# A change to a kernel

A Trainium2 kernel in Tile for eight cores. Each change is traced through the code before it is run; then its result is given, and at the end why.

## The inputs

From the reference program:

~~~python
D_MODEL = 2048
BATCH = 1
SEQ = 256
DEPTH = 1
CHUNK = 64
Q_BLOCK = 128
CONV_WIDTH = D_MODEL // 2
CONV_GROUPS = 8
CONV_K = 3
V_DIM = 128
N_HEADS = (D_MODEL - CONV_WIDTH) // V_DIM
QK_NOPE = 128
QK_ROPE = 64
Q_RANK = 768
KV_RANK = 512
ATTN_WIDTH = N_HEADS * V_DIM
MIX_WIDTH = CONV_WIDTH + ATTN_WIDTH
IN_WIDTH = 3 * CONV_WIDTH + Q_RANK + KV_RANK + QK_ROPE
D_FF = 4 * D_MODEL
ROPE_THETA = 10000.0
EPS = 1e-6
NEG_INF = -1e30
kernel_name = "hybrid_conv_mla_sandwich_block"
_drawn_inputs = setup_float32
def setup_float32(seed: int = 0) -> dict:
    key = jax.random.key(0)
    ks = jax.random.split(key, 17)
    def w(k, shape, fan_in):
        return jax.random.normal(k, shape, jnp.float32) * (fan_in ** -0.5)
    def gain(k, n):
        return 1.0 + 0.05 * jax.random.normal(k, (DEPTH, n), jnp.float32)
    return {
        "x": jax.random.normal(ks[0], (BATCH, SEQ, D_MODEL), jnp.float32),
        "pre_mix_g": gain(ks[1], D_MODEL),
        "w_in": w(ks[2], (DEPTH, D_MODEL, IN_WIDTH), D_MODEL),
        "conv_w": w(ks[3], (DEPTH, CONV_K, CONV_WIDTH), CONV_K),
        "q_norm_g": gain(ks[4], Q_RANK),
        "w_uq": w(ks[5], (DEPTH, Q_RANK, N_HEADS * (QK_NOPE + QK_ROPE)), Q_RANK),
        "kv_norm_g": gain(ks[6], KV_RANK),
        "w_ukv": w(ks[7], (DEPTH, KV_RANK, N_HEADS * (QK_NOPE + V_DIM)), KV_RANK),
        "conv_out_g": gain(ks[8], CONV_WIDTH),
        "attn_out_g": gain(ks[9], ATTN_WIDTH),
        "w_o": w(ks[10], (DEPTH, MIX_WIDTH, D_MODEL), MIX_WIDTH),
        "post_mix_g": gain(ks[11], D_MODEL),
        "pre_mlp_g": gain(ks[12], D_MODEL),
        "w_up": w(ks[13], (DEPTH, D_MODEL, D_FF), D_MODEL),
        "w_down": w(ks[14], (DEPTH, D_FF, D_MODEL), D_FF),
        "post_mlp_g": gain(ks[15], D_MODEL),
    }
def setup_float32(seed=0):
    import zlib
    import numpy as np
    out = dict(_drawn_inputs(seed))
    spreads = {}
    factors = {}
    for name, (base, spread) in spreads.items():
        noise = np.random.default_rng([zlib.crc32(name.encode()), seed]).standard_normal(out[name].shape)
        drawn = base * np.exp(spread * noise) if base else spread * noise
        out[name] = __import__('jax').numpy.asarray(drawn.astype(out[name].dtype))
    for name, factor in factors.items():
        out[name] = (out[name] * factor).astype(out[name].dtype)
    return out
def setup_inputs():
    return {k: jnp.asarray(v).astype(jnp.bfloat16) for k, v in setup_float32(0).items()}
~~~

## The kernel

This version passes the check below. Lines that stand in the diff are not repeated here, as marked.

~~~python
import contextlib
import math
import numpy as np
import ml_dtypes
import concourse.bass as bass
from concourse import mybir
BF = mybir.dt.bfloat16
F32 = mybir.dt.float32
ACTF = mybir.ActivationFunctionType
ALU = mybir.AluOpType
AX = mybir.AxisListType
ET = mybir.EngineType
ALL = ("core_a", "core_b", "hbm")
EPS = 1e-6
def input_shard_spec():
    return {
        "conv_w": (None, None, ALL),
        "w_uq": (None, None, ALL),
        "w_ukv": (None, None, ALL),
        "conv_out_g": (None, ALL),
        "attn_out_g": (None, ALL),
        "w_o": (None, None, ALL),
        "post_mix_g": (None, ALL),
        "w_up": (None, None, ALL),
        "w_down": (None, ALL, None),
    }
def _consts():
    lay = {}
    parts = {0: [], 1: []}
    pos = [0, 0]
    def put(g, name, arr):
        r, c = arr.shape
        a = np.zeros((128, c), np.float32)
        a[:r] = arr
        parts[g].append(a)
        lay[name] = (g, pos[g], pos[g] + c, r)
        pos[g] += c
    p = np.arange(256, dtype=np.float32)
    inv = np.power(np.float32(10000.0), -np.arange(0, 64, 2, dtype=np.float32) / np.float32(64.0)).astype(np.float32)
    ang = p[None, :] * inv[:, None]
    cos, sin = np.cos(ang), np.sin(ang)
    cos64 = np.concatenate([cos, cos], 0)
    sin64 = np.concatenate([-sin, sin], 0)
    dup = np.zeros((84, 128), np.float32)
    swp = np.zeros((84, 128), np.float32)
    for j in range(64):
        for h in (0, 64):
            dup[20 + j, h + j] = 1
            swp[20 + (j + 32) % 64, h + j] = 1
    put(0, "dup", dup)
    put(0, "swp", swp)
    put(0, "cosd", np.concatenate([cos64, cos64], 0))
    put(0, "sind", np.concatenate([sin64, sin64], 0))
    sw = np.zeros((128, 135), np.float32)
    for r in range(8):
        for t in range(16):
            sw[16 * r + t, 7 + 8 * t] = 1
    q = np.arange(128)
    put(1, "selw", sw)
    put(1, "sel2", (q[:, None] // 8 == q[None, :] // 8).astype(np.float32))
# ... lines 61 to 68 stand in the diff
        for j in range(2):
            for q in range(84):
# ... lines 71 to 83 stand in the diff
    G8 = [list(range(8))]
    def sync_dep(a, b):
        tc.add_manual_dep(a.ins, b.ins.name, mybir.DependencyInfo(mybir.DependencyClass.Sync, mybir.DependencyReason.DATA), reason="pace")
    with contextlib.ExitStack() as stack:
        sb = stack.enter_context(tc.sbuf_pool(name="sb", bufs=1))
        pp = stack.enter_context(tc.psum_pool(name="ps", bufs=1))
        early = contextlib.ExitStack()
        cur = [early.enter_context(tc.sbuf_pool(name="early", bufs=1))]
        def M(name, shape, dt=BF):
            return sb.tile(shape, dt, name=name)
        def S(name, shape, dt=BF, tag=None):
            return cur[0].tile(shape, dt, name=name, tag=tag or name)
# ... lines 96 to 102 stand in the diff
        yo = M("yo", [128, 8, 64])
        mr_ = [[M(f"mr{h}{j}", [128, 512]) for j in range(4)] for h in range(2)]
        og = M("og", [128, 2, 8, 256])
        recvs = [cg, sg, cvg, *atg, *yg, yo, *mr_[0], *mr_[1], og]
        stack.enter_context(tc.manual_schedule(engines={ET.PE, ET.DVE, ET.Activation, ET.Pool, ET.SP}))
        ident = M("ident", [128, 128])
        grow1 = S("grow1", [16, 128])
        nc.scalar.dma_start(out=grow1[:], in_=ins["pre_mix_g"][0, :].rearrange("(k p) -> k p", p=128))
        nc.scalar.dma_start(out=ident[:], in_=d_id[:, :])
        nc.scalar.preload_act_table_set("natural_log_exp_and_others")
        xs = [S(f"x{h}", [128, 2048]) for h in range(2)]
        for h in range(2):
            for q in range(2):
                nc.sync.dma_start(out=xs[h][:, q * 1024:(q + 1) * 1024], in_=x[0, h * 128:(h + 1) * 128, q * 1024:(q + 1) * 1024])
        pid = nc.sync.partition_id()
        pidv = nc.vector.partition_id()
        chain = []
        def ld(o, i, depth=4):
            d = nc.sync.dma_start(out=o, in_=i)
            if len(chain) >= depth:
                sync_dep(d, chain[-depth])
            chain.append(d)
            return d
        wc = S("wc", [128, 16, 256])
        for q in (3, 0, 1, 2):
# ... lines 128 to 145 stand in the diff
        ld(cb[1][:], d_cb[1][:, :])
        xo = M("xo", [128, 2, 256])
        for h in range(2):
            nc.sync.dma_start(out=xo[:, h, :], in_=x[0, bass.ds(pid * 16 + 128 * h, 16), :].rearrange("t (j f) -> (t j) f", j=8))
        gpr = M("gpr", [8, 256])
        nc.sync.dma_start(out=gpr[:], in_=ins["post_mlp_g"][0, :].rearrange("(j f) -> j f", j=8))
        wup = M("wup", [128, 16, 1024])
# ... lines 153 to 161 stand in the diff
        nc.gpsimd.memset(eps[:], EPS)
        eps2 = M("eps2", [128, 1], F32)
        nc.gpsimd.memset(eps2[:], EPS * EPS)
        zero = M("zero", [128, 1], F32)
        nc.gpsimd.memset(zero[:], 0.0)
        lsc = M("lsc", [128, 1], F32)
        nc.gpsimd.memset(lsc[:], 0.5 * math.log(1.0 / 192.0))
        grow2 = S("grow2", [24, 128])
        nc.gpsimd.memset(grow2[:], 0.0)
        grq = S("grq", [1, 1344])
        nc.gpsimd.memset(grq[:, 1280:1344], 1.0)
        nc.gpsimd.dma_start(out=grq[:, 0:768], in_=ins["q_norm_g"][:, :])
        nc.gpsimd.dma_start(out=grq[:, 768:1280], in_=ins["kv_norm_g"][:, :])
        nc.gpsimd.dma_start(out=grow2[0:16, :], in_=ins["pre_mlp_g"][0, :].rearrange("(k p) -> k p", p=128))
        nc.gpsimd.dma_start(out=grow2[16:18, :], in_=ins["post_mix_g"][0, :].rearrange("(k p) -> k p", p=128))
        nc.gpsimd.dma_start(out=grow2[18:19, :], in_=ins["conv_out_g"][:, :])
        nc.gpsimd.dma_start(out=grow2[19:20, :], in_=ins["attn_out_g"][:, :])
        nc.gpsimd.dma_start(out=grow2[20:23, :], in_=ins["conv_w"][0, :, :])
        identf = M("identf", [128, 128], F32)
        nc.gpsimd.tensor_copy(identf[:], ident[:])
        idE = S("idE", [128, 128], F32)
        nc.gpsimd.tensor_scalar(idE[:], ident[:], EPS / 2048, None, ALU.mult)
        nc.gpsimd.memset(wkv[:, 0, :], 0.0)
        nc.gpsimd.memset(wkv[:, 6, :], 0.0)
        nc.gpsimd.memset(wq[:, 9, :], 0.0)
        nc.gpsimd.dma_start(out=wq[0:12, 9, 0:192], in_=ins["w_uq"][0, 756:768, :])
        nc.gpsimd.dma_start(out=wkv[12:84, 0, :], in_=ins["w_ukv"][0, 0:72, :])
        nc.gpsimd.dma_start(out=wkv[0:20, 6, :], in_=ins["w_ukv"][0, 492:512, :])
        mlr = M("mlr", [1, 384])
        nc.gpsimd.memset(mlr[:], 0.0)
        nc.gpsimd.memset(mlr[:, 0:64], 1.0)
        nc.gpsimd.memset(mlr[:, 320:384], -1e30)
        def C(name):
            g, a, b, r = lay[name]
            return cb[g][:r, a:b]
        cnt = [0]
        def rsqrt(o, i, scale, n=128, bias=None, p0=0):
            cnt[0] += 1
            t = S(f"lnt{cnt[0]}", [128, o.shape[-1]], F32, tag="lnt%d_%d" % (o.shape[-1], cnt[0] % 2))
            nc.scalar.activation(t[p0:p0 + n, :], i, ACTF.Ln, bias=eps[p0:p0 + n, :], scale=scale)
            if bias is None:
                nc.scalar.activation(o, t[p0:p0 + n, :], ACTF.Exp, scale=-0.5)
            else:
                nc.scalar.activation(o, t[p0:p0 + n, :], ACTF.Exp, scale=-0.5, bias=bias)
        cc = stack.enter_context(tc.collective(replica_groups=G8, shared_outs=[t[:] for t in recvs], sems=19))
        sems = list(cc.sems)
        def bc(dst, src, pat, kind="repeat"):
            s = sems.pop(0)
            inc = cc.remote_dma_broadcast_einops(dst, src, remote_sem=s, **{kind: pat})
            cc.wait_inc(s, inc, acquire=[dst])
        def warm(b, n, w=128):
            pw = P(b, [128, 128])
            for _ in range(n):
                nc.tensor.matmul(pw[:, 0:w], ones[:], ones[:, 0:w], start=True, stop=True)
        warm(6, 32)
        gps = P(7, [128, 16], BF)
        nc.tensor.transpose(gps[:], grow1[:], ident[0:16, 0:16])
        gA = M("gA", [128, 16], F32)
        nc.vector.tensor_copy(gA[:], gps[:])
# ... lines 221 to 227 stand in the diff
        gB = M("gB", [128, 24], F32)
        def tr(h, b):
            hs = slice(h * 128, (h + 1) * 128)
            for k in range(4):
                kt = 4 * b + k
                nc.tensor.transpose(tb[b][:, k, hs], xs[h][:, kt * 128:(kt + 1) * 128], ident[:])
            if b == 3 or (b == 0 and h == 1):
                for k in range(4):
                    kt = 4 * b + k
                    nc.scalar.activation(hT[:, kt, hs], tb[b][:, k, hs], ACTF.Copy, scale=gA[:, kt:kt + 1])
            else:
                nc.vector.tensor_tensor(hT[:, 4 * b:4 * b + 4, hs], tb[b][:, :, hs], gA[:, 4 * b:4 * b + 4].unsqueeze(2).broadcast_to([128, 4, 128]), ALU.mult)
        def sqx(h):
            nc.scalar.activation(junk[h], xs[h][:], ACTF.Square, accum_out=ssx[:, h:h + 1])
        for h in range(2):
# ... lines 243 to 248 stand in the diff
            for j in range(2):
                nc.tensor.matmul(gps2[0:84, j:j + 1], gq1[0:1, 84 * j:84 * j + 84], ones[0:1, 0:1], start=True, stop=True)
            gps3 = P(6, [128, 24], BF)
            nc.tensor.transpose(gps3[:], grow2[:], ident[0:24, 0:24])
            nc.vector.tensor_copy(gc[:], gps2[0:84, 0:2])
# ... lines 254 to 282 stand in the diff
            nc.tensor.matmul(Rp[:, h * 128:(h + 1) * 128], ssx[:, h:h + 1].broadcast_to([128, 128]), identf[:], start=True, stop=True)
        R = S("R", [128, 256], F32)
        rsqrt(R[:], Rp[:], 1.0 / 2048)
        prq = P(7, [128, 2, 256])
        for i in range(2):
            for h in range(2):
                nc.tensor.matmul(prq[:, i, h * 128:(h + 1) * 128], ssx[:, h:h + 1].broadcast_to([128, 128]), idE[:], start=(i == 0 and h == 0), stop=False, skip_group_check=True)
        ev = S("ev", [128, 2], F32)
        nc.vector.tensor_scalar(ev[:], ssx[:], EPS / 2048, EPS * EPS, ALU.mult, ALU.add)
        gg2 = M("gg2", [128, 2], F32)
        nc.vector.tensor_copy(gg2[:], gB[:, bass.ds(pidv * 2, 2)])
        nc.vector.tensor_mul(gg2[:], gg2[:], gB[:, 16:18])
        nc.gpsimd.tensor_copy(wq[:, :, 192:224], wq[:, :, 160:192])
        nc.gpsimd.tensor_copy(wq[:, :, 224:256], wq[:, :, 128:160])
        cosR = S("cosR", [128, 256], F32)
        sinR = S("sinR", [128, 256], F32)
        nc.gpsimd.tensor_mul(cosR[:], R[:], C("cosd"))
        nc.gpsimd.tensor_mul(sinR[:], R[:], C("sind"))
        csT = S("csT", [128, 256])
        nc.gpsimd.tensor_copy(csT[0:64, :], C("cosd")[0:64, :])
        nc.gpsimd.tensor_copy(csT[64:128, :], C("sind")[64:128, :])
        R2 = S("R2", [128, 256], F32)
        nc.gpsimd.tensor_mul(R2[:], R[:], R[:])
        cgt = cg[:].rearrange("p r j f -> p (r j) f")
# ... lines 307 to 329 stand in the diff
        nc.scalar.activation(Rkv[:], lnq[:, 1, :], ACTF.Exp, scale=-0.5)
        Rq = S("Rq", [128, 256], F32)
        nc.scalar.activation(Rq[:], lnq[:, 0, :], ACTF.Exp, scale=-0.5, bias=lsc[:])
        kr1 = S("kr1", [128, 256], F32)
        kr2 = S("kr2", [128, 256], F32)
        krT = S("krT", [128, 256])
# ... lines 336 to 364 stand in the diff
            psc[a] = P(3 if a == 0 else 7, [128, nk])
            nc.tensor.matmul(psc[a][:], mlr[:, 0:128], mlr[:, 384 - nk:384], start=True, stop=False)
            nc.tensor.matmul(psc[a][:], qrT[:, qs], krT[:, 0:nk], start=False, stop=False)
            nc.tensor.matmul(psc[a][:], qT[:, qs], kT[:, 0:nk], start=False, stop=True)
            nmx = S(f"nmx{a}", [128, 1], F32)
            nc.vector.reduce_max(nmx[:], psc[a][:], AX.X, negate=True)
# ... lines 371 to 378 stand in the diff
            nc.vector.reciprocal(ri[a][:], rs[a][:])
            pn[a] = S(f"pn{a}", [128, nk])
            nc.vector.tensor_scalar(pn[a][:], pe[a][:], ri[a][:], None, ALU.mult)
            ppt[a] = P(4 if a == 0 else 0, [128, nk], BF)
# ... lines 383 to 420 stand in the diff
        nc.scalar.activation(ycs[:], be[:], ACTF.Square)
        warm(3, 12)
        pcs = P(0, [128, 256])
        nc.tensor.matmul(pcs[:], ones[:], ycs[:], start=True, stop=True)
        rc = S("rc", [128, 256], F32, tag="cosR")
        rsqrt(rc[:], pcs[:], 1.0 / 128)
        cvs = S("cvs", [128, 256])
        nc.vector.scalar_tensor_tensor(cvs[:], be[:], gB[:, 18:19], rc[:], ALU.mult, ALU.mult)
        bc(cvg[:], cvs[:], "R p f -> S p R f")
        early.close()
        cur[0] = stack.enter_context(tc.sbuf_pool(name="late", bufs=1, reuse_waits="tile"))
        sel2 = M("sel2", [128, 128], F32)
        nc.gpsimd.tensor_copy(sel2[:], C("sel2"))
        py = [P(1 + h, [128, 2, 128]) for h in range(2)]
        def wo_mm(h, k0, k1):
            for k in range(k0, k1):
                rhs = cvg[:, k, h * 128:(h + 1) * 128] if k < 8 else atg[h][:, k - 8, :]
                for ft in range(2):
# ... lines 439 to 445 stand in the diff
            ysb = ys[h][:, 0:128].bitcast(BF)
            ysq = S(f"ysq{h}", [128, 2, 128])
            nc.scalar.activation(ysq[:], py[h][:], ACTF.Square)
            for ft in range(2):
                nc.vector.tensor_scalar(ysb[:, ft * 128:ft * 128 + 128], py[h][:, ft, :], gg2[:, ft:ft + 1], None, ALU.mult)
            if h == 0:
                wo_mm(1, 0, 5)
            pys = P(3 if h == 0 else 0, [128, 1])
            for ft in range(2):
                nc.tensor.matmul(pys[:], ysq[:, ft, :], ones[:, 0:1], start=(ft == 0), stop=(ft == 1))
            nc.vector.tensor_copy(ys[h][:, 128:129], pys[:])
            bc(yg[h][:], ys[h][:], "R p f -> S p R f")
            if h == 0:
                wo_mm(1, 5, 8)
        yos = S("yos", [128, 8, 2, 2, 16])
        for h in range(2):
            for ft in range(2):
                nc.scalar.activation(yos[:, :, h, ft, :], py[h][:, ft, :].rearrange("p (s t) -> p s t", s=8), ACTF.Copy, scale=gB[:, 16 + ft:17 + ft])
# ... lines 464 to 475 stand in the diff
            ygk = yg[h][:, :, 0:128].bitcast(BF).rearrange("p r (a f) -> p r a f", a=2)
            hv = hts[h][:, ks, :].rearrange("p (r a) f -> p r a f", a=2)
            nc.vector.tensor_tensor(hv, ygk[:, k0 // 2:k1 // 2, :, :], Rys[h][:].unsqueeze(1).unsqueeze(1).broadcast_to([128, n, 2, 128]), ALU.mult)
        def h2_add(h, k0, k1):
            ks = slice(k0, k1)
            nc.vector.tensor_tensor(hts[h][:, ks, :], hts[h][:, ks, :], xg2[:, ks, h * 128:(h + 1) * 128], ALU.add)
        pb = [[P(4 + 2 * h + g, [128, 4, 128]) for g in range(2)] for h in range(2)]
        def up_mm(h, k0, k1):
            for k in range(k0, k1):
                for m in range(8):
                    nc.tensor.matmul(pb[h][m // 4][:, m % 4, :], wup[:, k, m * 128:(m + 1) * 128], hts[h][:, k, :], start=(k == 0 and m % 4 == 0), stop=(k == 15), skip_group_check=True)
        def act_fn(h):
            a = S(f"act{h}", [128, 8, 128])
            rl = S(f"rl{h}", [128, 8, 128])
            for g in range(2):
                gs = slice(4 * g, 4 * g + 4)
# ... lines 492 to 513 stand in the diff
            rj = S(f"rj{h}", [128, 16])
            nc.vector.scalar_tensor_tensor(rj[:], Rys[h][:, bass.ds(pidv * 16, 16)], 1.0, C("e16"), ALU.mult, ALU.mult, accum_out=ryo[:, h:h + 1])
        yv = yo[:].rearrange("p j (h a t) -> p j h a t", h=2, a=2)
        yp = S("yp", [128, 2, 2, 16, 8])
        for h in range(2):
            for b in range(2):
                nc.gpsimd.tensor_copy(yp[:, h, b, :, :], yv[:, :, h, b, :].rearrange("p j t -> p t j"))
        pz = P(3, [128, 2, 2, 128])
        for h in range(2):
            for b in range(2):
                nc.tensor.matmul(pz[:, h, b, :], yp[:, h, b, :, :].rearrange("p t j -> p (t j)"), ident[:], start=True, stop=True)
        pgp = P(2, [128, 256])
        nc.tensor.matmul(pgp[:], C("e8"), gpr[:], start=True, stop=True)
        acts = [act_fn(0), None]
        z = S("z", [128, 2, 256], F32)
        zj = S("zj", [128, 2, 256])
        zs = S("zs", [128, 2], F32)
        for h in range(2):
            nc.vector.scalar_tensor_tensor(z[:, h, :], pz[:, h, :, :].rearrange("p b f -> p (b f)"), ryo[:, h:h + 1], xo[:, h, :], ALU.mult, ALU.add)
# ... lines 533 to 539 stand in the diff
        nc.vector.tensor_scalar(rz1[:], pzs[:], 1.0 / 2048, EPS, ALU.mult, ALU.add)
        rz2 = S("rz2", [128, 2], F32)
        nc.vector.reciprocal(rz2[:], rz1[:])
        lz2 = S("lz2", [128, 2], F32)
        nc.scalar.activation(lz2[:], rz2[:], ACTF.Ln)
# ... lines 545 to 551 stand in the diff
            c0, c1_ = cols
            pd = P(j % 4 if bank is None else bank, [128, c1_ - c0])
            for m in range(8):
                nc.tensor.matmul(pd[:], acts[h][:, m, :], wdn[:, m, j * 512 + c0:j * 512 + c1_], start=(m == 0), stop=(m == 7))
            ms = S(f"ms{h}{j}{c0}", [128, c1_ - c0])
            if j % 2:
                nc.scalar.copy(ms[:], pd[:])
            else:
                nc.vector.tensor_copy(ms[:], pd[:])
            bc(mr_[h][j][:, c0:c1_], ms[:], "R (S t) f -> S (R t) f", kind="rearrange")
        pm = [P(4, [128, 256]), P(5, [128, 256])]
        def fsum(h, j8):
            o = selw0 + 7 - j8
            nc.tensor.matmul(pm[h][:], cb[1][:, o:o + 128], mr_[h][j8 // 2][:, (j8 % 2) * 256:(j8 % 2) * 256 + 256], start=(j8 == 0), stop=(j8 == 7))
        fin = {}
        def final_a(h):
            mj = S(f"mj{h}", [128, 256])
            mss = S(f"mss{h}", [128, 1], F32)
            nc.scalar.activation(mj[:], pm[h][:], ACTF.Square, accum_out=mss[:])
            pmg = S(f"pmg{h}", [128, 256], F32)
            nc.vector.tensor_mul(pmg[:], pm[h][:], gpost[:])
            fin[h] = (mss, pmg)
        def final_b(h):
            mss, pmg = fin[h]
            pms = P(6 + h, [128, 1])
            nc.tensor.matmul(pms[:], sel2[:], mss[:], start=True, stop=True)
            lm = S(f"lm{h}", [128, 1], F32)
            nc.scalar.activation(lm[:], pms[:], ACTF.Ln, bias=eps[:], scale=rz4[:, h:h + 1])
            rf = S(f"rf{h}", [128, 1], F32)
            nc.scalar.activation(rf[:], lm[:], ACTF.Exp, scale=-0.5, bias=lz2[:, h:h + 1])
            oo = S(f"oo{h}", [128, 256])
            nc.vector.scalar_tensor_tensor(oo[:], pmg[:], rf[:], z[:, h, :], ALU.mult, ALU.add)
            bc(og[:, h, :, :], oo[:], "R p f -> S p R f")
            nc.sync.dma_start(
                out=out[0, h * 128:(h + 1) * 128, :].rearrange("(r t) (j f) -> (t j) r f", t=16, j=8),
                in_=og[:, h, :, :])
        for j in range(4):
            down(0, j)
        down(1, 0)
        for j8 in range(6):
            fsum(0, j8)
        down(1, 1)
        for j8 in range(6, 8):
            fsum(0, j8)
        final_a(0)
        down(1, 2)
        final_b(0)
        down(1, 3, (0, 256), bank=3)
        down(1, 3, (256, 512), bank=0)
        for j8 in range(8):
            fsum(1, j8)
        final_a(1)
        final_b(1)
~~~

## The check

Each version is built for the chip and then run in the instruction-level simulator with its race detector on. The run must end, and the outputs must be finite and agree with the reference within bounds. A version can fail by a data race, a semaphore race, a deadlock, NaN or inf, wrong values, a read of memory that it has not written, or a refusal by the build. The simulator fills memory that was never written with NaN and refuses most reads of bytes that still belong to an earlier tile. Tile gives a tile its slot at its first write; tiles of one tag take their slots in the order in which the code first writes them, while other ready work may be reordered; a deadlock over slots is found when the kernel is built.

## Change 1, to the kernel above

~~~diff
--- before.py
+++ after.py
@@ -61,8 +61,9 @@
     put(1, "e8", (np.arange(8)[:, None] == q[None, :] % 8).astype(np.float32))
     put(1, "e16", (q[:, None] // 8 == np.arange(16)[None, :]).astype(np.float32))
     f = np.zeros((16, 256), np.float32)
-    f[0:16:2, 0:128] = 1.0 / 768
-    f[1:16:2, 128:256] = 1.0 / 512
+    f[0:16:2, 0:128] = 1.0
+    f[1:16:2, 128:256] = 1.0
+    sc = np.zeros((8, 84, 2), np.float32)
     cbs = [np.concatenate(parts[g], 1).astype(ml_dtypes.bfloat16) for g in range(2)]
     mk = np.zeros((8, 84, 4), np.float32)
     for c in range(8):
@@ -71,13 +72,15 @@
                 g = 168 * c + 84 * j + q
                 mk[c, q, 2 * j + 0] = g < 768
                 mk[c, q, 2 * j + 1] = 768 <= g < 1280
-    return cbs, lay, f, mk.astype(ml_dtypes.bfloat16)
+                sc[c, q, j] = 768 ** -0.5 if g < 768 else 512 ** -0.5
+    return cbs, lay, f.astype(ml_dtypes.bfloat16), sc, mk.astype(ml_dtypes.bfloat16)
 def kernel(tc, ins, outs):
     nc = tc.nc
-    cb_np, lay, f_np, mk_np = _consts()
+    cb_np, lay, f_np, sc_np, mk_np = _consts()
     d_id = nc.inline_tensor(np.eye(128, dtype=np.float32).astype(ml_dtypes.bfloat16), name="c_ident")
     d_cb = [nc.inline_tensor(cb_np[g], name=f"c_bf{g}") for g in range(2)]
     d_sqk = nc.inline_tensor(f_np, name="c_sqk")
+    d_sc = nc.inline_tensor(sc_np, name="c_sc")
     d_mk = nc.inline_tensor(mk_np, name="c_mk")
     out = outs[0]
     x = ins["x"]
@@ -96,7 +99,7 @@
         def P(b, shape, dt=F32):
             return pp.tile(shape, dt, name=f"bk{b}", tag=f"bk{b}")
         cg = M("cg", [84, 8, 2, 256])
-        sg = M("sg", [16, 256], F32)
+        sg = M("sg", [16, 512])
         cvg = M("cvg", [128, 8, 256])
         atg = [M(f"atg{h}", [128, 8, 128]) for h in range(2)]
         yg = [M(f"yg{h}", [128, 8, 129], F32) for h in range(2)]
@@ -128,18 +131,25 @@
             nc.sync.dma_start(out=wc[:, q * 4:(q + 1) * 4, :], in_=ins["w_in"][0, q * 512:(q + 1) * 512, bass.ds(pid * 168 + 2984, 256)].rearrange("(k p) f -> p k f", p=128))
         mk = S("mk", [84, 4])
         nc.sync.dma_start(out=mk[:], in_=d_mk[bass.ds(pid, 1), :, :].rearrange("o p f -> (o p) f"))
+        sqs = S("sqs", [84, 2], F32)
+        nc.sync.dma_start(out=sqs[:], in_=d_sc[bass.ds(pid, 1), :, :].rearrange("o p f -> (o p) f"))
         wq = S("wq", [84, 10, 256])
         wkv = S("wkv", [84, 7, 256])
-        ld(wq[:, 0:9, 0:192], ins["w_uq"][0, 0:756, :].rearrange("(k p) f -> p k f", p=84))
+        wv = S("wv", [128, 16, 3, 128])
+        def ld_wv(j, q):
+            return ld(wv[:, q * 4:(q + 1) * 4, j, :], ins["w_in"][0, q * 512:(q + 1) * 512, bass.ds(pid * 128 + 1024 * j, 128)].rearrange("(k p) f -> p k f", p=128))
+        for q in range(3):
+            ld_wv(2, q)
         ld(wkv[:, 1:6, :], ins["w_ukv"][0, 72:492, :].rearrange("(k p) f -> p k f", p=84))
         cb = [M(f"cb{g}", [128, cb_np[g].shape[1]]) for g in range(2)]
         ld(cb[0][:], d_cb[0][:, :])
-        sqk = M("sqk", [16, 256], F32)
+        sqk = M("sqk", [16, 256])
         nc.sync.dma_start(out=sqk[:], in_=d_sqk[:, :])
-        wv = S("wv", [128, 16, 3, 128])
-        for j in (2, 0, 1):
+        ld(wq[:, 0:9, 0:192], ins["w_uq"][0, 0:756, :].rearrange("(k p) f -> p k f", p=84))
+        gated = ld_wv(2, 3)
+        for j in (0, 1):
             for q in range(4):
-                ld(wv[:, q * 4:(q + 1) * 4, j, :], ins["w_in"][0, q * 512:(q + 1) * 512, bass.ds(pid * 128 + 1024 * j, 128)].rearrange("(k p) f -> p k f", p=128))
+                ld_wv(j, q)
         wo = M("wo", [128, 16, 256])
         for q in range(4):
             ld(wo[:, q * 4:(q + 1) * 4, :], ins["w_o"][0, q * 512:(q + 1) * 512, :].rearrange("(k p) f -> p k f", p=128))
@@ -153,9 +163,6 @@
         for q in range(16):
             ld(wup[:, q:(q + 1), :], ins["w_up"][0, q * 128:(q + 1) * 128, :].rearrange("(k p) f -> p k f", p=128))
         wdn = M("wdn", [128, 8, 2048])
-        for j in range(4):
-            for q in range(4):
-                ld(wdn[:, q * 2:(q + 1) * 2, j * 512:(j + 1) * 512], ins["w_down"][0, q * 256:(q + 1) * 256, j * 512:(j + 1) * 512].rearrange("(k p) f -> p k f", p=128))
         ones = M("ones", [128, 128])
         nc.gpsimd.memset(ones[:], 1.0)
         eps = M("eps", [128, 1], F32)
@@ -221,7 +228,7 @@
         ssx = S("ssx", [128, 2], F32)
         hT = S("hT", [128, 16, 256])
         xg2 = M("xg2", [128, 16, 256])
-        junk = [xg2[:, 8 * h:8 * h + 8, :].rearrange("p a b -> p (a b)") for h in range(2)]
+        junk = [wdn[:, h, :] for h in range(2)]
         tb = [P(b, [128, 4, 256], BF) for b in range(4)]
         gq1 = S("gq1", [1, 168])
         gc = S("gc", [84, 2], F32)
@@ -243,6 +250,8 @@
             for b in (3, 0, 1, 2):
                 tr(h, b)
         sqx(0)
+        def xg2_evac(b):
+            nc.vector.tensor_tensor(xg2[:, 4 * b:4 * b + 4, :], tb[b][:], gB[:, 4 * b:4 * b + 4].unsqueeze(2).broadcast_to([128, 4, 256]), ALU.mult)
         def gain_cols():
             nc.vector.tensor_copy(gq1[:], grq[:, bass.ds(pidv * 168, 168)])
             gps2 = P(7, [128, 32], F32)
@@ -254,29 +263,37 @@
             nc.vector.tensor_copy(gB[:], gps3[:])
         pc = [P(4 + j, [84, 256]) for j in range(2)]
         for k in list(range(12, 16)) + list(range(0, 12)):
-            if k == 8:
+            if k == 0:
                 gain_cols()
+                xg2_evac(3)
+                xg2_evac(0)
             for j in range(2):
                 nc.tensor.matmul(pc[j][:], wc[:, k, 88 + 84 * j:172 + 84 * j], hT[:, k, :], start=(k == 12), stop=(k == 11))
         cs = S("cs", [84, 2, 256])
         csq = S("csq", [84, 2, 256])
         nc.vector.tensor_scalar(cs[:, 0, :], pc[0][:], gc[:, 0:1], None, ALU.mult)
-        nc.scalar.activation(cs[:, 1, :], pc[1][:], ACTF.Copy, scale=gc[:, 1:2])
+        sync_dep(gated, nc.scalar.activation(cs[:, 1, :], pc[1][:], ACTF.Copy, scale=gc[:, 1:2]))
         bc(cg[:].rearrange("p r j f -> p r (j f)"), cs[:].rearrange("p j f -> p (j f)"), "R p f -> S p R f")
         for j in range(2):
-            nc.scalar.activation(csq[:, j, :], pc[j][:], ACTF.Square)
+            nc.scalar.activation(csq[:, j, :], pc[j][:], ACTF.Square, scale=sqs[:, j:j + 1])
         sqx(1)
-        warm(7, 10)
+        for j in range(4):
+            for q in range(4):
+                ld(wdn[:, q * 2:(q + 1) * 2, j * 512:(j + 1) * 512], ins["w_down"][0, q * 256:(q + 1) * 256, j * 512:(j + 1) * 512].rearrange("(k p) f -> p k f", p=128))
+        pu = {2: P(6, [128, 256])}
+        def conv_mm(j, k0, k1):
+            for k in range(k0, k1):
+                nc.tensor.matmul(pu[j][:], wv[:, k, j, :], hT[:, k, :], start=(k == 0), stop=(k == 15))
+        conv_mm(2, 0, 4)
         pss = P(4, [2, 256])
         for j in range(2):
             nc.tensor.matmul(pss[:], mk[:, 2 * j:2 * j + 2], csq[:, j, :], start=(j == 0), stop=(j == 1))
-        ssl = S("ssl", [2, 256], F32)
-        nc.vector.tensor_copy(ssl[:], pss[:])
-        bc(sg[:], ssl[:], "R p f -> S (R p) f")
-        warm(7, 30)
-        def xg2_evac(b):
-            nc.vector.tensor_tensor(xg2[:, 4 * b:4 * b + 4, :], tb[b][:], gB[:, 4 * b:4 * b + 4].unsqueeze(2).broadcast_to([128, 4, 256]), ALU.mult)
-        for b in (3, 0, 1):
+        ssl = S("ssl", [2, 2, 256])
+        nc.vector.tensor_copy(ssl[:, 0, :], pss[:])
+        nc.vector.tensor_sub(ssl[:, 1, :], pss[:], ssl[:, 0, :])
+        bc(sg[:], ssl[:].rearrange("p a f -> p (a f)"), "R p f -> S (R p) f")
+        conv_mm(2, 4, 12)
+        for b in (1, 2):
             xg2_evac(b)
         Rp = P(5, [128, 256])
         for h in range(2):
@@ -307,23 +324,26 @@
         pkr = P(3, [128, 2, 256])
         nc.tensor.matmul(pkr[:, 0, :], C("dup"), cgt[:, 15, :], start=True, stop=True)
         nc.tensor.matmul(pkr[:, 1, :], C("swp"), cgt[:, 15, :], start=True, stop=True)
-        pkv = P(4, [128, 512])
+        pk = P(4, [128, 256])
         for t in range(7):
-            nc.tensor.matmul(pkv[:, 0:256], wkv[:, t, 0:128], cgt[:, 9 + t, :], start=(t == 0), stop=(t == 6))
-        pq = P(5, [128, 2, 256])
+            nc.tensor.matmul(pk[:], wkv[:, t, 0:128], cgt[:, 9 + t, :], start=(t == 0), stop=(t == 6))
+        pq = [P(1, [128, 256]), P(5, [128, 256])]
         def q_mm(m):
             for t in range(10):
-                nc.tensor.matmul(pq[:, m, :], wq[:, t, m * 128:(m + 1) * 128], cgt[:, t, :], start=(t == 0), stop=(t == 9))
+                nc.tensor.matmul(pq[m][:], wq[:, t, m * 128:(m + 1) * 128], cgt[:, t, :], start=(t == 0), stop=(t == 9))
+        for i in range(2):
+            for a in range(2):
+                nc.tensor.matmul(prq[:, i, :], sqk[:, i * 128:(i + 1) * 128], sg[:, a * 256:(a + 1) * 256], start=False, stop=(a == 1), skip_group_check=True)
         q_mm(1)
-        nc.tensor.matmul(prq[:, 0, :], sqk[:, 0:128], sg[:], start=False, stop=True, skip_group_check=True)
-        nc.tensor.matmul(prq[:, 1, :], sqk[:, 128:256], sg[:], start=False, stop=True, skip_group_check=True)
+        q_mm(0)
         pvr = P(0, [128, 2])
         for tt in range(2):
-            nc.tensor.matmul(pvr[:, tt:tt + 1], sg[:, tt * 128:(tt + 1) * 128], sqk[:, 128:129], start=True, stop=True)
-        q_mm(0)
+            for a in range(2):
+                nc.tensor.matmul(pvr[:, tt:tt + 1], sg[:, a * 256 + tt * 128:a * 256 + (tt + 1) * 128], sqk[:, 128:129], start=(a == 0), stop=(a == 1))
+        pv = P(2, [128, 2, 128])
         for tt in range(2):
             for t in range(7):
-                nc.tensor.matmul(pkv[:, 256 + tt * 128:384 + tt * 128], cgt[:, 9 + t, tt * 128:(tt + 1) * 128], wkv[:, t, 128:256], start=(t == 0), stop=(t == 6))
+                nc.tensor.matmul(pv[:, tt, :], cgt[:, 9 + t, tt * 128:(tt + 1) * 128], wkv[:, t, 128:256], start=(t == 0), stop=(t == 6))
         lnq = S("lnq", [128, 2, 256], F32)
         nc.scalar.activation(lnq[:], prq[:], ACTF.Ln, bias=eps2[:])
         Rkv = S("Rkv", [128, 256], F32)
@@ -336,29 +356,24 @@
         nc.vector.tensor_mul(kr1[:], pkr[:, 0, :], cosR[:])
         nc.vector.tensor_mul(kr2[:], pkr[:, 1, :], sinR[:])
         nc.vector.tensor_add(krT[:], kr1[:], kr2[:])
-        xg2_evac(2)
         qrc = S("qrc", [128, 256], F32)
-        nc.vector.tensor_mul(qrc[:], pq[:, 1, :], csT[:])
+        nc.vector.tensor_mul(qrc[:], pq[1][:], csT[:])
         lnv = S("lnv", [128, 2], F32)
         nc.vector.tensor_add(lnv[:], pvr[:], ev[:])
         rv = S("rv", [128, 2], F32)
         nc.scalar.activation(lnv[:], lnv[:], ACTF.Ln)
         nc.scalar.activation(rv[:], lnv[:], ACTF.Exp, scale=-0.5)
         kT = S("kT", [128, 256])
-        nc.vector.tensor_mul(kT[:], pkv[:, 0:256], Rkv[:])
+        nc.vector.tensor_mul(kT[:], pk[:], Rkv[:])
         qrT = S("qrT", [128, 256])
         nc.vector.tensor_mul(qrT[:], qrc[:], Rq[:])
         qT = S("qT", [128, 256])
-        nc.vector.tensor_mul(qT[:], pq[:, 0, :], Rq[:])
+        nc.vector.tensor_mul(qT[:], pq[0][:], Rq[:])
         vt = S("vt", [128, 2, 128])
         for tt in range(2):
-            nc.scalar.activation(vt[:, tt, :], pkv[:, 256 + tt * 128:384 + tt * 128], ACTF.Copy, scale=rv[:, tt:tt + 1])
-        pu = {2: P(6, [128, 256]), 0: P(1, [128, 256]), 1: P(2, [128, 256])}
-        def conv_mm(j, k0, k1):
-            for k in range(k0, k1):
-                nc.tensor.matmul(pu[j][:], wv[:, k, j, :], hT[:, k, :], start=(k == 0), stop=(k == 15))
+            nc.scalar.activation(vt[:, tt, :], pv[:, tt, :], ACTF.Copy, scale=rv[:, tt:tt + 1])
         psc, pe, rs, ri, pn, ppt, pT, po, osq, ats = ([None, None] for _ in range(10))
-        conv_mm(2, 0, 12)
+        conv_mm(2, 12, 16)
         for a in range(2):
             nk = 128 * (a + 1)
             qs = slice(a * 128, (a + 1) * 128)
@@ -371,8 +386,8 @@
             pe[a] = S(f"pe{a}", [128, nk])
             rs[a] = S(f"rs{a}", [128, 1], F32)
             nc.scalar.activation(pe[a][:], psc[a][:], ACTF.Exp, bias=nmx[:], accum_out=rs[a][:])
-        conv_mm(2, 12, 16)
-        conv_mm(0, 0, 6)
+        pu[0] = P(1, [128, 256])
+        conv_mm(0, 0, 8)
         for a in range(2):
             nk = 128 * (a + 1)
             ri[a] = S(f"ri{a}", [128, 1], F32)
@@ -383,38 +398,46 @@
             for kt in range(a + 1):
                 nc.tensor.transpose(ppt[a][:, kt * 128:(kt + 1) * 128], pn[a][:, kt * 128:(kt + 1) * 128], ident[:])
             if a == 0:
-                conv_mm(0, 6, 9)
+                conv_mm(0, 8, 11)
+        ce = S("ce", [128, 256], F32, tag="kr1")
         for a in range(2):
             nk = 128 * (a + 1)
+            if a == 1:
+                nc.vector.tensor_mul(ce[:], pu[2][:], R2[:])
             pT[a] = S(f"pT{a}", [128, nk])
             nc.vector.tensor_copy(pT[a][:], ppt[a][:])
-        conv_mm(0, 9, 12)
+        conv_mm(0, 11, 14)
         for a in range(2):
             po[a] = P(5 if a == 0 else 3, [128, 128])
             for kt in range(a + 1):
                 nc.tensor.matmul(po[a][:], vt[:, kt, :], pT[a][:, kt * 128:(kt + 1) * 128], start=(kt == 0), stop=(kt == a))
             osq[a] = S(f"osq{a}", [128, 128])
             nc.scalar.activation(osq[a][:], po[a][:], ACTF.Square)
-        conv_mm(0, 12, 16)
-        ce = S("ce", [128, 256], F32, tag="kr1")
-        nc.vector.tensor_mul(ce[:], pu[2][:], R2[:])
+        conv_mm(0, 14, 16)
+        pu[1] = P(2, [128, 256])
+        conv_mm(1, 0, 4)
         cu = S("cu", [128, 258], F32)
         nc.gpsimd.memset(cu[:, 0:2], 0.0)
+        nc.vector.tensor_mul(cu[:, 2:258], pu[0][:], ce[:])
+        c1 = S("c1", [128, 256], F32, tag="qrc")
+        ro = [None, None]
         for a in range(2):
             pos_ = P(7 if a == 0 else 4, [128, 128])
             nc.tensor.matmul(pos_[:], ones[:], osq[a][:], start=True, stop=True)
-            ro = S(f"ro{a}", [128, 128], F32)
-            rsqrt(ro[:], pos_[:], 1.0 / 128)
+            ro[a] = S(f"ro{a}", [128, 128], F32)
+            rsqrt(ro[a][:], pos_[:], 1.0 / 128)
+            if a == 0:
+                nc.scalar.activation(c1[:], cu[:, 2:258], ACTF.Copy, scale=gB[:, 22:23])
+        conv_mm(1, 4, 16)
+        be = S("be", [128, 256], F32, tag="kr2")
+        def send_at(a):
             ats[a] = S(f"ats{a}", [128, 128])
-            nc.vector.scalar_tensor_tensor(ats[a][:], po[a][:], gB[:, 19:20], ro[:], ALU.mult, ALU.mult)
+            nc.vector.scalar_tensor_tensor(ats[a][:], po[a][:], gB[:, 19:20], ro[a][:], ALU.mult, ALU.mult)
             bc(atg[a][:], ats[a][:], "R p f -> S p R f")
-        conv_mm(1, 0, 16)
-        nc.vector.tensor_mul(cu[:, 2:258], pu[0][:], ce[:])
-        c1 = S("c1", [128, 256], F32, tag="qrc")
-        nc.scalar.activation(c1[:], cu[:, 2:258], ACTF.Copy, scale=gB[:, 22:23])
+        send_at(0)
         nc.vector.scalar_tensor_tensor(c1[:], cu[:, 1:257], gB[:, 21:22], c1[:], ALU.mult, ALU.add)
+        send_at(1)
         nc.vector.scalar_tensor_tensor(c1[:], cu[:, 0:256], gB[:, 20:21], c1[:], ALU.mult, ALU.add)
-        be = S("be", [128, 256], F32, tag="kr2")
         nc.vector.tensor_mul(be[:], c1[:], R[:])
         nc.vector.tensor_mul(be[:], pu[1][:], be[:])
         ycs = S("ycs", [128, 256])
@@ -439,7 +462,7 @@
                     nc.tensor.matmul(py[h][:, ft, :], wo[:, k, ft * 128:(ft + 1) * 128], rhs, start=(k == 8 and ft == 0), stop=(k == 7), skip_group_check=True)
         for h in range(2):
             wo_mm(h, 8, 16)
-        warm(3, 30)
+        warm(3, 16)
         wo_mm(0, 0, 8)
         ys = [S(f"ys{h}", [128, 129], F32) for h in range(2)]
         for h in range(2):
@@ -464,12 +487,6 @@
         bc(yo[:], yos[:].rearrange("p s h a t -> p s (h a t)"), "R p S f -> S p R f", kind="rearrange")
         hts = [S(f"h2_{h}", [128, 16, 128]) for h in range(2)]
         Rys = [S(f"Ry{h}", [128, 128]) for h in range(2)]
-        def h2_norm(h):
-            st = S(f"st{h}", [128, 1], F32)
-            nc.vector.reduce_sum(st[:], yg[h][:, :, 128:129].rearrange("p r o -> p (r o)"), AX.X)
-            pry = P(0 if h == 0 else 3, [128, 128])
-            nc.tensor.matmul(pry[:], st[:].broadcast_to([128, 128]), identf[:], start=True, stop=True)
-            rsqrt(Rys[h][:], pry[:], 1.0 / 2048)
         def h2_mul(h, k0, k1):
             ks = slice(k0, k1)
             n = (k1 - k0) // 2
@@ -492,22 +509,35 @@
                 nc.scalar.activation(rl[:, gs, :], pb[h][g][:], ACTF.Relu)
                 nc.vector.tensor_mul(a[:, gs, :], rl[:, gs, :], rl[:, gs, :])
             return a
-        def h2_all(h):
-            pts = [0, 2, 6, 10, 16]
-            for i in range(5):
-                if i < 4:
-                    h2_mul(h, pts[i], pts[i + 1])
-                if i > 0:
-                    h2_add(h, pts[i - 1], pts[i])
-        warm(3, 50)
-        h2_norm(0)
-        h2_all(0)
-        up_mm(0, 0, 2)
-        h2_norm(1)
-        h2_all(1)
-        up_mm(0, 2, 6)
-        for k in range(6, 16):
-            up_mm(1, k - 6, k - 5)
+        warm(3, 30)
+        def h2_st(h):
+            st = S(f"st{h}", [128, 1], F32)
+            nc.vector.reduce_sum(st[:], yg[h][:, :, 128:129].rearrange("p r o -> p (r o)"), AX.X)
+            pry = P(0 if h == 0 else 3, [128, 128])
+            nc.tensor.matmul(pry[:], st[:].broadcast_to([128, 128]), identf[:], start=True, stop=True)
+            rsqrt(Rys[h][:], pry[:], 1.0 / 2048)
+        h2_st(0)
+        h2_mul(0, 0, 2)
+        h2_mul(0, 2, 6)
+        h2_add(0, 0, 2)
+        h2_mul(0, 6, 10)
+        h2_add(0, 2, 6)
+        up_mm(0, 0, 4)
+        h2_st(1)
+        h2_mul(0, 10, 16)
+        h2_add(0, 6, 10)
+        h2_mul(1, 0, 2)
+        h2_add(0, 10, 16)
+        h2_mul(1, 2, 6)
+        h2_add(1, 0, 2)
+        h2_mul(1, 6, 10)
+        h2_add(1, 2, 6)
+        h2_mul(1, 10, 16)
+        h2_add(1, 6, 10)
+        h2_add(1, 10, 16)
+        up_mm(0, 4, 8)
+        for k in range(8, 16):
+            up_mm(1, k - 8, k - 7)
             up_mm(0, k, k + 1)
         ryo = S("ryo", [128, 2], F32)
         for h in range(2):
@@ -533,7 +563,7 @@
             nc.scalar.activation(zj[:, h, :], z[:, h, :], ACTF.Square, accum_out=zs[:, h:h + 1])
         gpost = S("gpost", [128, 256])
         nc.scalar.copy(gpost[:], pgp[:])
-        up_mm(1, 10, 13)
+        up_mm(1, 8, 12)
         pzs = P(3, [128, 2])
         nc.tensor.matmul(pzs[:], sel2[:], zs[:], start=True, stop=True)
         rz1 = S("rz1", [128, 2], F32)
@@ -545,7 +575,7 @@
         rz4 = S("rz4", [128, 2], F32)
         nc.vector.tensor_mul(rz4[:], rz2[:], rz2[:])
         nc.vector.tensor_scalar(rz4[:], rz4[:], 1.0 / 2048, None, ALU.mult)
-        up_mm(1, 13, 16)
+        up_mm(1, 12, 16)
         acts[1] = act_fn(1)
         selw0 = lay["selw"][1]
         def down(h, j, cols=(0, 512), bank=None):
~~~

### Trace

1. Hunks in order.
 - `_consts`: `f` holds 1.0 and becomes bf16; new `sc` [8,84,2] f32, returned and inlined as `d_sc`.
 - `sg` becomes [16,512] bf16.
 - Loads: new `sqs`; `wv` and `wq` reordered; `sqk` bf16; `gated` is one `wv` load; `wdn` loads move down.
 - `junk` aliases `wdn[:, h, :]` instead of `xg2`.
 - `xg2_evac` moves up; gains are taken at k==0; `csq` uses `scale=sqs`; `sync_dep(gated, ...)`; two warms are dropped; `pu[2]` (bank 6) starts early; `ssl` is split into two halves.
 - q/k/v: `pk` bank 4, `pq` banks 1 and 5, `pv` bank 2, doubled matmuls for `prq` and `pvr`.
 - Attention/conv interleave: `ce`, `cu`, `c1`, `send_at` move; `pu[0]` bank 1, `pu[1]` bank 2.
 - `warm(3, 16)`; `h2_norm`/`h2_all` become `h2_st` and a hand-interleaved list; `up_mm` splits change.

2. Norm arithmetic. Previously csq held x², and `sqk` applied 1/768 or 1/512. Now `Square` with scale 768**-0.5 or 512**-0.5 gives x²/768 or x²/512. The index is g = 168c+84j+q, the same as for `mk`: core 0, j=0 is all q; core 4, j=1, q=12 is g=768, the first kv; core 7, j=1, q=20 is g=1280, masked in both columns. `sqs` is [84,2] f32 from an f32 `d_sc`, so SP makes no cast. The trace agrees with the old value.

3. The hi/lo split. `ssl[:, 0, :]` is bf16(pss), and `ssl[:, 1, :]` = pss minus that, in bf16. The subtraction has one PSUM input and one SBUF input, within the Trainium skill's PSUM page limit of one PSUM tensor input per VectorE instruction. The send is [2,512] bf16 into `(R p) f` = [16,512], matching `sg`. Even rows are q and odd rows kv, matching `f[0:16:2, 0:128]` and `f[1:16:2, 128:256]`. The two matmuls with a=0,1 add hi and lo, leaving about 2^-17 relative error. `d_sqk` and `sqk` are both bf16.

4. Do the doubled `prq` matmuls accumulate correctly? `prq` fills bank 7 (2x256x4 = 2048 bytes). Only (i=0,h=0) of the idE matmuls has start; the PSUM page says that this clears the bank's bits, so the other idE matmuls overwrite their columns and set bits. All four sqk matmuls have `start=False` and add. For `pvr` in bank 0, column tt=0 finishes (a=0 start, a=1 stop) before tt=1's start clears bits, and data is kept. `pv` works the same way: seven t per tt, one group after the other. No open group loses a sum.

5. Could `gated` close a cycle? `sync_dep(d, chain[-depth])` makes the first wait for the second, so `gated` on SP waits for the ACT copy of `cs[:, 1, :]`. That copy needs `pc[1]` (wc and x loads, issued before `gated`), `hT`, and `gc`. `gc` needs `grq`, loaded by Pool, and `ones`, a Pool memset. Earlier PE work includes the transposes of `grow1` (ACT queue) and `grow2` (Pool queue). DVE work before it includes `xg2_evac(3)` and `(0)`, needing `tb` and `gB`. ACT's earlier `sqx(0)` writes `wdn`, whose loads now come later in the code. Nothing in that set sits behind `gated` on SP. `mk`, `sqs`, `wkv`, `cb[0]`, `sqk` and `wq` all precede it. No cycle is found; the edge points from an earlier-written instruction to a later one, and the printed lines show no rule against that.

6. Does junk in `wdn` corrupt the weights? `sqx(0)` and `sqx(1)` write `wdn[:, 0, :]` and `wdn[:, 1, :]`, 2048 columns each, the shape of `xs`. The sixteen `ld(wdn...)` are written after `sqx(1)`, so the loads with q=0 (k 0..1) get a write-after-write wait on ACT. The other loads cover k 2..7. All 16 still run: 4 j by 4 q. `down` is traced later. The order is closed by code position and tracking.

7. Are all of `xg2` and `tb` consumed before their banks are reused? Evacuation order is 3, 0 at k==0, then 1, 2 after the `sg` send. `pvr` (bank 0), `pq[0]` (1), `pv` (2) and `pkr` (3) are traced after those. `gB` is written at the end of `gain_cols()`, before the first `xg2_evac`. `xg2` is written in all four quarters before `h2_add`.

8. Bank chains, with PE and DVE in code order.
 - Bank 6: warm, gps3, `pu[2]` (k 0..3, 4..11, 12..15: 16 in all), read by `ce`.
 - Bank 4: pc[0], pss, pk, ppt[0], pos_ for a=1, pb. Readers csq, ssl, kT, pT[0] and rsqrt each precede the next writer.
 - Bank 5: pc[1], Rp, pq[1], po[0]; readers csq, R's Ln, qrc.
 - Bank 1: tb, pq[0], `pu[0]`; qT reads before `pu[0]` starts.
 - Bank 2: tb, pv, `pu[1]`; `pv` is read earlier on ACT.
 - Bank 3: pkr, psc[0], po[1], `warm(3, 12)`; that warm waits for `send_at(1)`, which waits for ro[1].
 No writer waits for a reader that sits behind it.

9. Conv/attention tail, checked as a cycle. DVE: pT[0], ce, pT[1], cu, ats[0], c1, ats[1], c1, be. ACT: osq, ro[0], c1 copy, ro[1], ycs. PE: conv 0 to 16, conv 1 0..4, pos_ twice, conv 1 4..16. `cu` needs `pu[0]`, complete after `conv_mm(0, 14, 16)` (8+3+3+2 = 16). The `c1` copy needs `cu`; ats[0] needs ro[0], ahead of that copy; ats[1] needs ro[1], behind it. All edges point forward. `cu[:, 0:2]` is zeroed before `cu[:, 1:257]` is read. Tags kr1, qrc and kr2 were last read by krT and qrT, both earlier.

10. MLP part. `up_mm(0, 0, 4)` reads k 0..3; `h2_add(0, 0, 2)` and `h2_add(0, 2, 6)` precede it. h=0 muls cover 0-2, 2-6, 6-10, 10-16, and adds the same; h=1 likewise, each add behind its mul. `up_mm(0, 4, 8)` follows, then k=8..15 for h=0 with 0..7 for h=1, then 8..12 and 12..16: every k once. `h2_st(1)` uses bank 3 after `warm(3, 30)`; its sum on DVE needs only `yg[1]`.

11. Loads and semaphores. `wv` j=2 q=0..2, then q=3, then j=0,1: 12 loads. `send_at` keeps atg0, atg1 before cvg. Sends stay at 1+1+2+1+2+1+9+2 = 19, equal to `sems=19`. `sqs` adds 8 bytes and `sqk` loses 512, so no space question arises.

12. Weighing: the riskiest new accesses are the `junk` writes into `wdn`, closed by the loads standing after `sqx(1)`, and the forward edge on `gated`, closed by none of its inputs lying behind `gated` on SP. No fault is met, so a pass is forecast, with some doubt left on the forward edge.

Verdict before the run: it passes the check (chance of passing: 80 in 100).

### Result

The version passed the check.

## Why change 1 passed

A near version deadlocked:

~~~text
concourse.bass_interp.DeadlockException: Deadlock detected!
Core 0, ins I-159, InstDMACopy from kernel.py::124 deadlocked waiting for instruction I-395, InstActivation from kernel.py::278 to complete in instruction I-159
Core 0, ins I-160, InstDMACopy from kernel.py::124 deadlocked waiting for instruction I-159, InstDMACopy from kernel.py::124 to start in instruction I-160
Core 0, ins I-161, InstDMACopy from kernel.py::124 deadlocked waiting for instruction I-160, InstDMACopy from kernel.py::124 to start in instruction I-161
Core 0, ins I-165, InstDMACopy from kernel.py::124 deadlocked waiting for instruction I-164, InstDMACopy from concourse/ker
~~~

From that version to this one:

~~~diff
--- before.py
+++ after.py
@@ -164,7 +164,4 @@
             ld(wup[:, q:(q + 1), :], ins["w_up"][0, q * 128:(q + 1) * 128, :].rearrange("(k p) f -> p k f", p=128))
         wdn = M("wdn", [128, 8, 2048])
-        for j in range(4):
-            for q in range(4):
-                ld(wdn[:, q * 2:(q + 1) * 2, j * 512:(j + 1) * 512], ins["w_down"][0, q * 256:(q + 1) * 256, j * 512:(j + 1) * 512].rearrange("(k p) f -> p k f", p=128))
         ones = M("ones", [128, 128])
         nc.gpsimd.memset(ones[:], 1.0)
@@ -281,4 +278,7 @@
             nc.scalar.activation(csq[:, j, :], pc[j][:], ACTF.Square, scale=sqs[:, j:j + 1])
         sqx(1)
+        for j in range(4):
+            for q in range(4):
+                ld(wdn[:, q * 2:(q + 1) * 2, j * 512:(j + 1) * 512], ins["w_down"][0, q * 256:(q + 1) * 256, j * 512:(j + 1) * 512].rearrange("(k p) f -> p k f", p=128))
         pu = {2: P(6, [128, 256])}
         def conv_mm(j, k0, k1):
~~~

The riskiest place is the new alias `junk = [wdn[:, h, :] for h in range(2)]` together with the new edge `sync_dep(gated, ...)`. `sqx(0)` and `sqx(1)` scribble on `wdn`, which the `w_down` loads also fill. The passing version writes those loads directly after `sqx(1)`, so the loads into k rows 0 and 1 wait for the Squares.

In the near version the sixteen `ld(wdn...)` stood right after `wdn = M(...)`, ahead of both `sqx` calls. Then the scratch writes had to wait for the loads. The loads sit behind `gated` on SP (through the queue and `sync_dep(d, chain[-depth])`), and `gated` waits for the `cs[:, 1, :]` activation. That activation stands behind `sqx(0)` on ACT in the manual schedule. The ring closes: ACT Square, `wdn` load, `gated`, `cs` activation, ACT Square.

The message fits. I-159, a DMA, waits for activation I-395 to complete, and I-160 and I-161 queue behind it. Counted back from the hunk header `-281,4`, line 278 of the near version is the `sync_dep(gated, ...)` line, so I-395 is the `cs` activation, and I-159, the load made in `ld` that waits for it, is `gated`; the Square link is not in the printed part. The deciding rule is that overlapping accesses to a buffer are ordered as the code writes them. The old order would also have let the Square overwrite weights already loaded.

On a chip. No chip run of this version is shown, and a pass in the simulator leaves that open.

The trace in hindsight. The forecast was right. Step 6 decided it: the `wdn` loads stand after `sqx(1)`, so scratch comes first and weights last. Step 5 noted the same fact, "whose loads now come later in the code", which keeps `sqx(0)` from waiting for loads that stand behind `gated` on SP; it did not spell out the ring that the old place would close.

Step 5 holds in "No cycle is found; the edge points from an earlier-written instruction to a later one": `gated` is written earlier and waits for the later-written activation. Step 12 means the same by "the forward edge on `gated`". The doubt left there is settled by the run. Recounts hold: 16 `wdn` loads, 19 sends, conv 8+3+3+2 = 16.

To carry over. When scratch output is aliased onto a weight buffer and a DMA is made to wait for a later compute instruction, check that the buffer's loads are written after the scratch writes; otherwise scratch waits for those loads, and the ring closes if they are queued behind the gated DMA and the compute instruction stands behind the scratch.
